# A change to a kernel

A Trainium2 kernel in raw Bass. Each change is traced through the code before it is run; then its result is given, and at the end why.

## The inputs

From the reference program:

~~~python
D_MODEL = 1024
BATCH = 1
SEQ = 512
DEPTH = 1
GRID_W = 64
CTX_LEN = 256
DN_HEADS = 4
DN_DK = 128
DN_DV = 128
DN_QK = DN_HEADS * DN_DK
DN_WIDTH = DN_HEADS * DN_DV
DN_CONV_DIM = 2 * DN_QK + DN_WIDTH
SHORT_CONV = 7
CHUNK = 64
CF_CH = 512
CF_K = 31
D_MIX = DN_WIDTH + CF_CH
OFF_Z = DN_CONV_DIM
OFF_BA = OFF_Z + DN_WIDTH
OFF_CF = OFF_BA + 4 * DN_HEADS
D_IN = OFF_CF + 2 * CF_CH
N_EXPERTS = 64
TOP_K = 6
N_GROUPS = 8
TOPK_GROUPS = 4
D_EXPERT = 256
D_SHARED = 256
ROUTED_SCALE = 2.5
MOE_BLOCK = 128
EPS = 1e-6
DEPTH_2 = 2
HEAD_DIM = 64
D_MIX_2 = D_MODEL
N_GH = 4
GROUP_W = N_GH * HEAD_DIM
IDX_HEADS = 8
IDX_DIM = 64
TOPK_MAX = 256
RET_THETA = 10000.0
GLA_DK = HEAD_DIM // 2
GLA_RANK = 16
GLA_TAU = 16.0
DIFF_DK = HEAD_DIM // 2
ROPE_THETA = 500000.0
ROPE_FRAC = 4
D_FF = 4 * D_MODEL
Q_BLOCK = 128
NEG_INF = -1e30
IN_COLS = sum(IN_SPLITS)
_drawn_inputs = setup_inputs
def setup_inputs(seed=0):
    out = dict(first_inputs(seed))
    for name, value in second_inputs(seed + 1).items():
        if name != "x":
            out[name + "_2"] = value
    return out
def setup_inputs(seed=0):
    import zlib
    import numpy as np
    out = dict(_drawn_inputs(seed))
    spreads = {}
    factors = {'c_ctx': 3.892,
     'dn_norm_g': 2.672,
     'cf_ln_g': 2.974,
     'cf_ln_b': 3.465,
     'attn_pre_g_2': 2.794,
     'attn_post_g_2': 5.723,
     'mlp_pre_g_2': 5.631,
     'mlp_post_g_2': 5.83,
     'gla_ba_2': 5.307,
     'lam_q1_2': 5.341,
     'lam_k1_2': 4.022,
     'lam_q2_2': 8.0,
     'lam_k2_2': 6.051,
     'head_norm_g_2': 5.362}
    for name, (base, spread) in spreads.items():
        noise = np.random.default_rng([zlib.crc32(name.encode()), seed]).standard_normal(out[name].shape)
        drawn = base * np.exp(spread * noise) if base else spread * noise
        out[name] = jnp.asarray(drawn.astype(out[name].dtype))
    for name, factor in factors.items():
        out[name] = (out[name] * factor).astype(out[name].dtype)
    return out
~~~

## The kernel

This version passes the check below. Parts that the changes do not touch are left out, as marked.

~~~python
from contextlib import ExitStack
import math
import numpy as np
import concourse.bass as bass
from concourse import mybir
F32 = mybir.dt.float32
I32 = mybir.dt.int32
U32 = mybir.dt.uint32
ACT = mybir.ActivationFunctionType
ALU = mybir.AluOpType
AX = mybir.AxisListType
P = 128
T = 512
NT = T // P
D = 1024
KD = D // P
# ... lines 17 to 30 left out
        self.sem = nc.alloc_semaphore(name)
        ctx.sems.append(self.sem)
        self.n = self.base = 0
    def up(self, by=1):
        self.n += by
        return by
# ... lines 37 to 42 left out
        self.nc, self.banks, self.ident = nc, banks, ident
        self.turned, self.copied = Signal(ctx, nc, name + "_turned"), Signal(ctx, nc, name + "_copied")
    def pe(self, blocks):
        n = self.turned.n
        if n >= len(self.banks):
            self.nc.tensor.wait_ge(self.copied.sem, n - len(self.banks) + 1)
        for src, bank_cols in blocks:
            mm = self.nc.tensor.transpose(self.banks[n % len(self.banks)][0:src.shape[1], bank_cols], src,
                                          self.ident[0:src.shape[0], 0:src.shape[0]])
        mm.then_inc(self.turned.sem, self.turned.up())
# ... lines 53 to 60 left out
        self.bank, self.ones, self.out = bank, ones, out
        self.halves = [(w.rearrange("(k p) n -> p k n", p=P)[:, :, c:c + self.HALF], cond)
                       for w, cond in jobs for c in range(0, w.shape[1], self.HALF)]
        self.tiles = len(self.halves) // 2
        self.loaded = [Signal(ctx, nc, f"{name}_loaded{r}") for r in range(len(slots))]
        self.step, self.scaled, self.reduced, self.copied = (
            Signal(ctx, nc, f"{name}_{s}") for s in ("step", "scaled", "reduced", "copied"))
        self.stored = [Signal(ctx, nc, f"{name}_stored{r}") for r in range(2)]
        self.given, self.product, self.copy = 0, 0, 0
# ... lines 70 to 108 left out
    def pe(self):
        n = self.product
        self.product += 1
        pe = self.nc.tensor
        pe.wait_ge(self.scaled.sem, 2 * (n + 1))
        if n >= 1:
            pe.wait_ge(self.copied.sem, n)
        pe.matmul(self.bank, self.ones, self.acc[n % 2], start=True, stop=True).then_inc(self.reduced.sem, self.reduced.up())
# ... lines 117 to 130 left out
class RowModulation:
# ... lines 132 to 136 left out
        self.tiles = len(self.parts)
        self.loaded = [Signal(ctx, nc, f"{name}_loaded{r}") for r in range(len(slots))]
        self.product, self.copied = Signal(ctx, nc, f"{name}_product"), Signal(ctx, nc, f"{name}_copied")
# ... lines 140 to 145 left out
    def pe(self, bank, half):
        n, pe, depth, width = self.product.n, self.nc.tensor, len(self.slots), self.COLS // self.GROUPS
        w, cond = self.slots[n % depth], self.parts[n][1]
        if half == 0:
            pe.wait_ge(self.loaded[n % depth].sem, 16 * (n // depth + 1))
            if n >= 1:
                pe.wait_ge(self.copied.sem, n)
        for k in range(half * KD // 2, (half + 1) * KD // 2):
            for g in range(self.GROUPS):
                mm = pe.matmul(bank[32 * g:32 * g + 1, 0:width], cond[:, k:k + 1], w[:, k, g * width:(g + 1) * width],
                               start=k == 0, stop=k == KD - 1)
        if half == 1:
            mm.then_inc(self.product.sem, self.product.up())
    def act(self, bank):
        n, act, width = self.copied.n, self.nc.scalar, self.COLS // self.GROUPS
        used = 32 * (self.GROUPS - 1) + 1
        act.wait_ge(self.product.sem, n + 1)
        if n >= 2:
            act.wait_ge(self.stored[n % 2].sem, 16 * (n // 2))
        act.activation(self.rows[n % 2][0:used, :], bank[0:used, 0:width], ACT.Copy).then_inc(self.copied.sem, self.copied.up())
# ... lines 166 to 168 left out
    def wait_stored(self, eng):
        for r in range(2):
            eng.wait_ge(self.stored[r].sem, 16 * (self.tiles // 2))
NC_ = 256
NCT = NC_ // P
TA = NC_ + T
NTA = TA // P
H1 = 4
TAPS = 7
PAD = TAPS // 2
A_COLS = (0, 512, 1024, 1536, 2048, 2064, 2576, 3088)
# ... lines 180 to 183 left out
V_MOD, V_GMIX, V_C, V_CC, V_CFB, V_CONV = 0, 16, 24, 32, 40, 44
# ... lines 185 to 187 left out
AK_ID, AK_TRI, AK_BLK, AK_HALF, AK_ONE, AK_EYE = (n * P for n in (0, 1, 3, 4, 6, 7))
# ... lines 189 to 212 left out
def mixers(nc, X, x_in, c, ctx_in, c_ctx, w_mod, b_mod, g_mix, w_in, w_out, conv_w, a_log, dt_bias, norm_g,
           cf_w, cf_b, cf_ln_g, cf_ln_b, c_2, mod_w_2, mod_later, consts):
    pe_, act_, dve_, pool_ = nc.tensor, nc.scalar, nc.vector, nc.gpsimd
    with Scope(nc) as ctx:
        def sb(name, cols, parts=P, dt=F32):
            return ctx.enter_context(nc.sbuf_tensor(f"{name}_a", [parts, cols], dt))
        def sig(name):
            return Signal(ctx, nc, f"{name}_a")
        CBW = TA + 4 * PAD
        COW = CBW - 2 * PAD
        AR = sb("arena", KD * TA + H1 * TA + 2 * CBW + 2 * COW)
        ring = sb("ring", 2 * 4096)
        K = sb("consts", AK_COLS)
        QK = sb("kT_qT", H1 * TA + H1 * T)
        TOK = sb("tok", 2 * NTA * 512)
        Z = sb("z", NT * 512)
        CFO = sb("cf_o", 8 * T + NT * 512)
        SQ = sb("squares", 2 * TA)
# ... lines 231 to 233 left out
        VR, VC = SQ, sb("vcols", 2 * P)
        MC = sb("modcols", 32)
        S = sb("small", 512)
        NG, LG, LB = sb("norm_g", P), sb("ln_g", 512), sb("ln_b", 512)
        PS = ctx.enter_context(nc.psum_tensor("ps_a", [P, 8, 512], F32))
        def part(tile, first, n, **k):
            v = tile[:, first:first + n]
            return v.rearrange("p (a b) -> p a b", **k) if k else v
        x3 = part(X, 0, NT * D, a=NT)
        c3 = part(Z, 0, NCT * D, a=NCT)
        xn = part(TOK, 0, NTA * D, a=NTA)
        hT = part(AR, 0, KD * TA, a=KD)
        vT = part(AR, KD * TA, H1 * TA, a=H1)
        o_ = (KD + H1) * TA
        cb = [part(AR, o_ + n * CBW, CBW) for n in range(2)]
        co = [part(AR, o_ + 2 * CBW + n * COW, COW) for n in range(2)]
        kT, qT = part(QK, 0, H1 * TA, a=H1), part(QK, H1 * TA, H1 * T, a=H1)
        ktok, vtok = part(TOK, 0, NTA * 512, a=NTA), part(TOK, NTA * 512, NTA * 512, a=NTA)
# ... lines 252 to 254 left out
        ident, ones = part(K, AK_ID, P), part(K, AK_ONE, P)
# ... lines 256 to 258 left out
        vc, vb = part(VC, 0, P), part(VC, P, P)
        mc = part(MC, 0, 32, b=2)
        ms, rs = S[:, 0:8], S[:, 8:16]
        COND = sb("cond", 48)
        cse_all, cse, cse2, csc, csc2 = COND[:, 0:24], COND[:, 0:16], COND[:, 16:24], COND[:, 24:40], COND[:, 40:48]
        csc_k = csc.rearrange("p (s k) -> p k s", s=2)
        own_v, own_a, own_g = sig("dve"), sig("act"), sig("pool")
        minus_half = S[:, 472:488]
        def heads4(a):
            return a.rearrange("p (h w) -> p h w", h=4)
        def rep(m, n=4):
            return m.rearrange("p (o w) -> p o w", o=1).to_broadcast([P, n, m.shape[1]])
        def cols(w, a, b):
# ... lines 272 to 281 stand in the diff
        taken, owed = [0], [False]
        def product(out, lhsT, rhs, start, stop):
            mm = pe_.matmul(out, lhsT, rhs, start=start, stop=stop)
            if owed[0]:
                owed[0] = False
                mm.then_inc(w_used.sem, w_used.up())
            return mm
        def slot(n):
            k, w = tiles[n].shape[1], tiles[n].shape[2]
# ... lines 291 to 296 stand in the diff
            n = taken[0]
            taken[0] += 1
            owed[0] = n > w_used.n
            pe_.wait_ge(w_loaded[slot_of[n]].sem, 16 * loads_of(n))
            return slot(n)
        ld_ident, ld_const, ld_x, ld_ctx, ld_vec, ld_gate, ld_bc = (sig(n) for n in ("ld_ident", "ld_const", "ld_x", "ld_ctx", "ld_vec", "ld_gate", "ld_bc"))
# ... lines 303 to 305 left out
        dtb, alog = S[:, 48:56], S[:, 56:64]
        def loads_sp(sp):
            sp.dma_start(K[:, AK_ID:AK_TRI], consts[:, AK_ID:AK_TRI]).then_inc(ld_ident.sem, ld_ident.up(16))
            sp.dma_start(x3, x_in.rearrange("(t p) d -> p t d", p=P)).then_inc(ld_x.sem, ld_x.up(16))
            sp.dma_start(c3, ctx_in.rearrange("(t p) d -> p t d", p=P)).then_inc(ld_ctx.sem, ld_ctx.up(16))
        def loads_act(act):
# ... lines 312 to 314 left out
            for r, src in ((V_MOD, b_mod[0:D]), (V_MOD + 8, b_mod[D:2 * D]), (V_GMIX, g_mix), (V_C, c), (V_CC, c_ctx), (V_CFB, cf_b)):
# ... lines 316 to 326 left out
        vec_turned, vec_cols, silu_e, silu = sig("vec_turned"), sig("vec_cols"), sig("silu_e"), sig("silu")
        ps_zero = sig("ps_zero")
        def cond_pe():
            pe_.wait_ge(ld_ident.sem, 16)
            pe_.wait_ge(ld_vec.sem, 16 * N_VEC)
            pe_.transpose(PS[:, 0, 0:P], VR[:, 0:P], ident)
            pe_.transpose(PS[:, 0, P:P + CB2 + 8], VR[0:CB2 + 8, P:2 * P], ident[0:CB2 + 8, 0:CB2 + 8]).then_inc(vec_turned.sem, vec_turned.up())
        def cond_act():
            act_.wait_ge(vec_cols.sem, 1)
# ... lines 336 to 342 stand in the diff
            dve_.tensor_scalar(cse_all, cse_all, 1.0, None, ALU.add).then_inc(own_v.sem, own_v.up())
            dve_.wait_ge(own_v.sem, own_v.n)
            dve_.reciprocal(cse_all, cse_all).then_inc(own_v.sem, own_v.up())
            dve_.wait_ge(own_v.sem, own_v.n)
            dve_.tensor_tensor(csc, cse, vc[:, V_C:V_C + 16], ALU.mult).then_inc(silu.sem, silu.up())
# ... lines 348 to 415 stand in the diff
        BEFORE_STATE = 0
        def later_halves(s):
            if s == 0:
# ... lines 419 to 423 left out
        p_mm, p_ev, cb_zero, conv, conv_silu = sig("p_mm"), sig("p_ev"), sig("cb_zero"), sig("conv"), sig("conv_silu")
        X0 = NC_ + 2 * PAD
        def spans(n):
# ... lines 427 to 444 stand in the diff
        def proj_act():
            def silu_of(n):
                act_.wait_ge(conv.sem, n + 1)
                b = co[n % 2]
                if n < 8:
                    act_.activation(dst(n)[:, 0:NC_], b[:, 0:NC_], ACT.Silu)
                    act_.activation(dst(n)[:, NC_:TA], b[:, X0:X0 + T], ACT.Silu).then_inc(conv_silu.sem, conv_silu.up())
# ... lines 452 to 471 stand in the diff
                    dve_.wait_ge(conv_silu.sem, n - 1)
                a = spans(n)
                b, o = cb[n % 2], co[n % 2][:, a:COW]
                chunk = (4 + n) % 12 if n < 8 else n - 8
                for j in range(TAPS):
                    tap = vc[:, V_CONV + 12 * j + chunk:V_CONV + 12 * j + chunk + 1]
                    src = b[:, a + j:COW + j]
                    if j == 0:
                        ins = dve_.tensor_scalar(o, src, tap, None, ALU.mult)
                    else:
                        ins = dve_.scalar_tensor_tensor(o, src, tap, o, ALU.mult, ALU.add)
                    signal = conv if j == TAPS - 1 else own_v
                    ins.then_inc(signal.sem, signal.up())
                    dve_.wait_ge(signal.sem, signal.n)
        z_mm, z_ev, ba_mm, ba_ev, cg_mm, ca_mm, cf_ev = (sig(n) for n in ("z_mm", "z_ev", "ba_mm", "ba_ev", "cg_mm", "ca_mm", "cf_ev"))
        ba_row, ba_rows, BAR = sig("ba_row"), sig("ba_rows"), SQ[:, 0:NC_]
        def glu_pe(signal, free):
            w = take()
            for cch in range(4):
                if free is not None:
                    pe_.wait_ge(free.sem, cch + 1)
                for k in range(KD):
                    mm = product(PS[:, 4 + cch, :], w[:, k, cch * P:(cch + 1) * P], hT[:, k, NC_:TA], start=k == 0, stop=k == KD - 1)
                mm.then_inc(signal.sem, signal.up())
        def ba_pe():
            w = take()
            pe_.wait_ge(l_ev.sem, 12)
            for k in range(KD):
                for j in range(NTA // 2):
                    mm = product(PS[32 * j:32 * j + 16, 0, 0:NC_], w[:, k, :], hT[:, k, j * NC_:(j + 1) * NC_], start=k == 0, stop=k == KD - 1)
            mm.then_inc(ba_mm.sem, ba_mm.up())
        def ba_turn_pe():
            pe_.wait_ge(ba_row.sem, 1)
            for half in range(2):
                mm = pe_.transpose(PS[:, 1, half * P:half * P + 80], BAR[0:80, half * P:(half + 1) * P], ident[0:80, 0:80])
            mm.then_inc(ba_rows.sem, ba_rows.up())
        def z_pe():
            w = take()
            for t in range(NT):
# ... lines 511 to 514 left out
                for k in range(KD):
                    mm = product(PS[:, 2 + t % 2, :], hT[:, k, NC_ + t * P:NC_ + (t + 1) * P], w[:, k, :], start=k == 0, stop=k == KD - 1)
                mm.then_inc(z_mm.sem, z_mm.up())
        def glu_act():
            for cch in range(4):
                act_.wait_ge(cg_mm.sem, 1 + cch)
                act_.activation(cy[:, cch, :], PS[:, 4 + cch, :], ACT.Sigmoid).then_inc(cf_ev.sem, cf_ev.up())
        def ba_act():
            act_.wait_ge(ba_mm.sem, 1)
            act_.activation(BAR[0:80, :], PS[0:80, 0, 0:NC_], ACT.Copy).then_inc(ba_row.sem, ba_row.up())
        def ba_rows_act():
            act_.wait_ge(ba_rows.sem, 1)
            ba_s = S[:, 64:160].rearrange("p (s d c) -> p s d c", s=NTA, d=2)
            for half in range(2):
                src = PS[:, 1, half * P:half * P + 96].rearrange("p (j c) -> p j c", c=32)[:, :, 0:8]
                act_.activation(ba_s[:, half::2, 0, :], src, ACT.Copy).then_inc(ba_ev.sem, ba_ev.up())
            for step in range(NTA):
                t = TILE_AT[1][step]
                at = t % 2 * P + t // 2 * 32 + 8
                act_.activation(ba_s[:, step, 1, :], PS[:, 1, at:at + 8], ACT.Copy).then_inc(ba_ev.sem, ba_ev.up())
# ... lines 535 to 539 left out
        def cf_product_dve(cch):
            dve_.wait_ge(cf_ev.sem, cch + 1)
            dve_.wait_ge(ca_mm.sem, cch + 1)
            y = cy[:, cch, :]
            dve_.tensor_tensor(y, y, PS[:, 4 + cch, :], ALU.mult).then_inc(cf_read.sem, cf_read.up())
            dve_.wait_ge(cf_read.sem, cf_read.n)
        def cf_conv_dve(cch):
            y, o = cy[:, cch, :], cc[:, cch, :]
            mid = GROWS - 1
            dve_.tensor_scalar(o, y, vb[:, mid * 4 + cch:mid * 4 + cch + 1], vc[:, V_CFB + cch:V_CFB + cch + 1], ALU.mult, ALU.add).then_inc(own_v.sem, own_v.up())
# ... lines 550 to 565 left out
        def squares_act():
            for m in range(8):
                act_.wait_ge(conv_silu.sem, m + 1 if m < 4 else m + 5)
                act_.activation(sqb[m], vec_of(m)[0], ACT.Square).then_inc(l_sq.sem, l_sq.up())
        def l2_act():
            for n in range(2):
                for m in range(4 * n, 4 * n + 4):
                    act_.wait_ge(l_mm.sem, m + 1)
                    _, pieces, bank = vec_of(m)
                    for j, (a, b) in enumerate(pieces):
                        act_.activation(sqb[m][:, a:b], PS[:, bank + j, 0:b - a], ACT.Ln, bias=EPS).then_inc(l_ev.sem, l_ev.up())
                act_.wait_ge(l_ev.sem, l_ev.n)
                act_.activation(sq_all[n], sq_all[n], ACT.Exp, scale=-0.5,
                                bias=0.0 if n == 0 else -0.5 * float(np.log(P))).then_inc(l_rs.sem, l_rs.up())
# ... lines 580 to 1049 left out
        def cf_copy_act():
            for t in range(NT):
                b = cfturn.bank(act_)
                act_.activation(cft[:, t, :], b, ACT.Copy, accum_out=mu[:, t:t + 1]).then_inc(cfturn.copied.sem, cfturn.copied.up())
        def cf_square_act():
            act_.wait_ge(cf_sum.sem, 1)
            for t in range(NT):
                act_.activation(cc[:, t, :], cft[:, t, :], ACT.Square, bias=mu[:, t:t + 1], accum_out=vr[:, t:t + 1]).then_inc(cf_sq.sem, cf_sq.up())
        def cf_root_act():
            act_.wait_ge(cf_sq.sem, NT)
            act_.activation(vr, vr, ACT.Ln, scale=1.0 / 512, bias=EPS).then_inc(own_a.sem, own_a.up())
            act_.wait_ge(own_a.sem, own_a.n)
            act_.activation(vr, vr, ACT.Exp, scale=-0.5).then_inc(cf_rs.sem, cf_rs.up())
# ... lines 1063 to 1099 left out
        def heads_dve():
# ... lines 1101 to 1110 left out
            for t in range(NT):
                for half in range(2):
                    c_ = slice(half * 512, (half + 1) * 512)
# ... lines 1114 to 1116 left out
                    dve_.tensor_tensor(tmp, PS[:, n % 4, :], GB[:, c_], ALU.mult).then_inc(own_v.sem, own_v.up())
                    dve_.wait_ge(own_v.sem, own_v.n)
                    dve_.tensor_tensor(x3[:, t, c_], x3[:, t, c_], tmp, ALU.add).then_inc(w_fin.sem, w_fin.up())
        def heads_out_act(k):
            turn = cturn_h if k >= 4 else dturn_h
            b = turn.bank(act_)
            act_.activation(heT[:, k, :], b, ACT.Copy).then_inc(turn.copied.sem, turn.copied.up())
        def heads_turn_pe(k):
            turn, src = (cturn_h, cft) if k >= 4 else (dturn_h, o3)
            turn.pe([(src[:, t, (k % 4) * P:(k % 4 + 1) * P], slice(t * P, (t + 1) * P)) for t in range(NT)])
# ... lines 1127 to 1139 left out
        def heads_pe():
            w = [take(), None]
            pe_.wait_ge(w_loaded[slot_of[taken[0]]].sem, 16 * loads_of(taken[0]))
            w[1] = slot(taken[0])
            def out_pe(n, k):
                t, half, c = n // 2, n % 2, (k + 4) % KD
                return product(PS[:, n % 4, :], heT[:, c, t * P:(t + 1) * P], w[c // 4][:, c % 4, half * 512:(half + 1) * 512],
# ... lines 1147 to 1159 left out
                    mm = out_pe(n, k)
                mm.then_inc(w_mm.sem, w_mm.up())
        block = ctx.enter_context(nc.Block())
        @block.sync
# ... lines 1164 to 1170 stand in the diff
                    later.load(sp, 0)
                    sp.wait_ge(z_mm.sem, NT)
                    for m in range(1, later.tiles):
# ... lines 1174 to 1180 stand in the diff
            for dst, src in ((GB, mod_later[0:D]), (GBB, b_mod[2 * D:3 * D])):
                sp.dma_start(dst[:, :], src.rearrange("(a n) -> a n", a=1).to_broadcast([P, D])).then_inc(ld_gate.sem, ld_gate.up(16))
        @block.gpsimd
        def _(pool):
            root_pool()
            heads_pool()
# ... lines 1187 to 1194 stand in the diff
            glu_pe(ca_mm, cf_ev)
            ba_pe()
            turn_kv_pe()
            ba_turn_pe()
            z_pe()
            delta_pe()
            heads_pe()
# ... lines 1202 to 1211 stand in the diff
            l2_act()
            ba_act()
            turned_kv_act()
            ba_rows_act()
# ... lines 1216 to 1219 left out
            z_act((2, 3))
            delta_act()
            heads_act()
            later.wait_stored(act)
# ... lines 1224 to 1232 stand in the diff
                cf_product_dve(cch)
                cf_conv_dve(cch)
            cf_product_dve(2)
            cf_product_dve(3)
# ... lines 1237 to 1247 left out
N_BIG, LOOPED, UNROLL, N_EARLY = 16, 2, 2, 3
EMPTY = 65536
N_PAIR = (NE - N_BIG) // 2
N_OVER = 32
N_HUGE = 2
N_STATIC = N_PAIR + N_BIG + N_HUGE - LOOPED
FIRST_OVER = N_PAIR + N_BIG + N_HUGE
# ... lines 1255 to 1258 left out
BK_ID, BK_STRICT, BK_ONES, BK_TOK, BK_IOTA = 0, P, 2 * P, 3 * P, 3 * P + NT
# ... lines 1260 to 1264 left out
def moe_constants():
# ... lines 1266 to 1276 left out
    first = np.maximum(N_EARLY - np.arange(NE), 0) * 1024.0
    c[0, BK_EARLY:BK_EARLY + NE] = first
    c[0:NE, BK_FIRST] = first
# ... lines 1280 to 1282 left out
def moe(nc, X, mod, b_mod, g_ffn, router_w, router_bias, w_gate, w_up, w_down, s_gate, s_up, s_down,
        g_final, consts, XN, tile_src, tile_dst, tile_loaded, first_vectors, vectors_loaded, unit, first_rs):
    pe_, act_, dve_, pool_ = nc.tensor, nc.scalar, nc.vector, nc.gpsimd
    h_rows = nc.dram_tensor("h_rows", [T, D], F32).ap()
    y_rows = nc.dram_tensor("y_rows", [T * 8, D], F32).ap()
    with Scope(nc) as ctx:
        def sb(name, cols, parts=P, dt=F32):
            return ctx.enter_context(nc.sbuf_tensor(f"{name}_m", [parts, cols], dt))
        def sig(name):
            return Signal(ctx, nc, f"{name}_m")
        HT = sb("hT", KD * T)
# ... lines 1294 to 1299 left out
        K = sb("consts", BK_COLS)
        VR, VC, MC = sb("vrows", P), sb("vcols", 64), sb("modcols", 16)
        S = sb("small", 64)
        SA, AT = sb("silu", 2 * DE), sb("aT", 2 * DE)
# ... lines 1304 to 1312 left out
        IDX, IDY = sb("index", RING_IO, dt=I32), sb("indexy", RING_IO, dt=I32)
        CI = sb("passes", CI_OVER + N_OVER, dt=I32)
        CF = sb("passesf", 4 + N_OVER)
        CB = sb("ranks", 16)
        OR, M2 = sb("order", NE), sb("rank_rows", 3 * NE + N_OVER + 1)
# ... lines 1318 to 1321 left out
        PS = ctx.enter_context(nc.psum_tensor("ps_m", [P, 8, 512], F32))
        x3 = X[:, :].rearrange("p (t d) -> p t d", t=NT)
        sh3 = SH[:, :].rearrange("p (t d) -> p t d", t=NT)
        xn = XN[:, :].rearrange("p (t d) -> p t d", t=NT)
        SQV = HT[:, 2 * D:4 * D]
        hT = HT[:, :].rearrange("p (k t) -> p k t", k=KD)
        rw = RW[:, :].rearrange("p (k e) -> p k e", k=KD)
        ident, strict, ones = K[:, BK_ID:BK_ID + P], K[:, BK_STRICT:BK_STRICT + P], K[:, BK_ONES:BK_ONES + P]
        ms, rs = S[:, 0:8], S[:, 8:12]
        minus_half = S[:, 40:44]
        own_v, own_a, own_g = sig("dve"), sig("act"), sig("pool")
# ... lines 1333 to 1341 left out
        vec_turned, vec_cols, mod_cols, gb_ready = sig("vec_turned"), sig("vec_cols"), sig("mod_cols"), sig("gb_ready")
        def vec_pe():
            pe_.wait_ge(ld_const.sem, 16)
            pe_.wait_ge(ld_vec.sem, 16 * 3)
            pe_.transpose(PS[:, 0, 0:40], VR[0:40, :], ident[0:40, 0:40]).then_inc(vec_turned.sem, vec_turned.up())
        def mod_dve():
            dve_.wait_ge(vec_turned.sem, 1)
            dve_.tensor_copy(VC[:, 0:40], PS[:, 0, 0:40]).then_inc(vec_cols.sem, vec_cols.up())
            dve_.wait_ge(vec_cols.sem, 1)
            dve_.tensor_tensor(MC[:, :], VC[:, 24:40], VC[:, 0:16], ALU.add).then_inc(own_v.sem, own_v.up())
            dve_.wait_ge(own_v.sem, own_v.n)
            dve_.scalar_tensor_tensor(MC[:, 8:16], MC[:, 8:16], 1.0, VC[:, 16:24], ALU.add, ALU.mult).then_inc(mod_cols.sem, mod_cols.up())
# ... lines 1354 to 1356 left out
        sq, rs_s, xn_s, fin_sq, fin_rs = sig("sq"), sig("rs"), sig("xn"), sig("fin_sq"), sig("fin_rs")
# ... lines 1358 to 1362 left out
        def norm_act():
            for t in range(2):
                act_.activation(HT[:, t * D:(t + 1) * D], x3[:, t, :], ACT.Square, accum_out=ms[:, t:t + 1]).then_inc(sq.sem, sq.up())
            act_.wait_ge(rs_s.sem, 1)
            for t in range(2, NT):
                act_.activation(xn[:, t, :], x3[:, t, :], ACT.Copy, scale=rs[:, t:t + 1]).then_inc(xn_a.sem, xn_a.up())
            act_.wait_ge(mod_cols.sem, 1)
            for k in range(1, KD, 2):
                bank = oturn.bank(act_)
                act_.activation(hT[:, k, :], bank, ACT.Identity, scale=MC[:, 8 + k:9 + k], bias=MC[:, k:k + 1]).then_inc(oturn.copied.sem, oturn.copied.up())
# ... lines 1373 to 1386 left out
        def norm_dve():
            dve_.wait_ge(rs_s.sem, 1)
            for t in range(2):
                dve_.tensor_scalar(xn[:, t, :], x3[:, t, :], rs[:, t:t + 1], None, ALU.mult).then_inc(xn_s.sem, xn_s.up())
            dve_.wait_ge(mod_cols.sem, 1)
            for k in range(0, KD, 2):
                bank = eturn.bank(dve_)
                dve_.tensor_scalar(hT[:, k, :], bank, MC[:, 8 + k:9 + k], MC[:, k:k + 1], ALU.mult, ALU.add).then_inc(eturn.copied.sem, eturn.copied.up())
# ... lines 1395 to 1478 left out
        cnt, above_n, ties, rank, big, cap, base, tmp, extra, nob, upto, jump, before, huge, behind = [CB[0:NE, n:n + 1] for n in range(15)]
        order_p = PS[:, 6, 64:64 + NE]
        base_row, cap_row, jump_row = [RS[:, n * NE:(n + 1) * NE].rearrange("p (o e) -> p o e", o=1).to_broadcast([P, NT, NE]) for n in range(3)]
        def ranks_dve():
# ... lines 1483 to 1489 left out
            V.scalar_tensor_tensor(JK[0:NE, NE:2 * NE], PS[0:NE, 0, 0:NE], cnt, K[0:NE, BK_ELOWER:BK_ELOWER + NE], ALU.is_equal, ALU.mult,
                                   accum_out=ties).then_inc(own_v.sem, own_v.up())
# ... lines 1492 to 1679 left out
        def single_passes(r):
            both = N_EARLY <= r < N_EARLY + N_HUGE
            first = N_PAIR + r + min(max(r - N_EARLY, 0), N_HUGE)
# ... lines 1683 to 1768 left out
        def pool_blocks():
# ... lines 1770 to 1800 left out
            first = FIRST_OVER - LOOPED
# ... lines 1802 to 2015 left out
        def combine_dve():
# ... lines 2017 to 2021 left out
            def scale(t):
# ... lines 2023 to 2030 left out
            for t in range(NT):
# ... lines 2032 to 2038 left out
                for half in range(2):
                    cols = slice(half * 512, (half + 1) * 512)
# ... lines 2041 to 2061 left out
        def combine_act():
            def next_square(t):
                act_.wait_ge(final_s.sem, t + 1)
                act_.activation(HT[:, t * D:(t + 1) * D], x3[:, t, :], ACT.Square, scale=1.0 / math.sqrt(D),
                                accum_out=nrm_ms[:, t:t + 1]).then_inc(nrm_sq.sem, nrm_sq.up())
# ... lines 2067 to 2086 left out
        def _(sp):
            def cols(w, a, b):
                return w.rearrange("(k p) n -> p k n", p=P)[:, :, a:b]
# ... lines 2090 to 2168 left out
PW = sum(b - a for a, b in SEGS)
# ... lines 2170 to 2210 left out
def layers(nc, X, x_out, c_2, positions, mods, next_mod_w, params, consts, first_ring, first_loaded, unit, VR, ld_vec, first_rs):
    pe_, act_, dve_, pool_ = nc.tensor, nc.scalar, nc.vector, nc.gpsimd
    NL = len(params)
    with Scope(nc) as ctx:
        signals = []
        def sb(name, cols, parts=P, dt=F32):
            return ctx.enter_context(nc.sbuf_tensor(f"{name}_l", [parts, cols], dt))
        def sig(name):
            signals.append(Signal(ctx, nc, f"{name}_l"))
            return signals[-1]
        HT = sb("hT", KD * T)
        AR = sb("arena", PW * NT + 12 * T)
        ring = sb("ring", (RING - 1) * 8 * 512)
        PN = sb("pT_notsel", 4096)
        SM = sb("work", 2048)
        K = sb("consts", K_COLS)
        GR = sb("gates", D)
        CS = sb("cossin", 2 * NT * NFREQ)
        VC = sb("vcols", R_ALL)
        MC = sb("modcols", 32)
        GL = sb("gla", 3 * T)
        S = sb("small", 304)
# ... lines 2233 to 2236 left out
        PS = ctx.enter_context(nc.psum_tensor("ps_l", [P, 8, 512], F32))
        x3 = X[:, :].rearrange("p (t d) -> p t d", t=NT)
        hT = HT[:, :].rearrange("p (k t) -> p k t", k=KD)
        proj = AR[:, 0:PW * NT].rearrange("p (t c) -> p t c", t=NT)
        TB = AR[:, PW * NT:PW * NT + 12 * T].rearrange("p (b t) -> p b t", b=12)
        xn = PN[:, :].rearrange("p (t d) -> p t d", t=NT)
# ... lines 2243 to 2249 left out
        ident = unit[:, :]
# ... lines 2251 to 2272 left out
        own_v = own_dve[0]
        def cols(w, a, b):
            return w.rearrange("(k p) n -> p k n", p=P)[:, :, a:b]
# ... lines 2276 to 2285 left out
        tiles = [t for p in params for t in tiles_of(p)]
# ... lines 2287 to 2289 left out
        w_used = sig("w_used")
# ... lines 2291 to 2296 left out
        def take(hold=False):
            n = taken[0]
            taken[0] += 1
            if not hold:
                owed[0] = n - w_used.n
            pe_.wait_ge(w_loaded[n % RING].sem, 16 * (n // RING + 1))
            return slot(n)
        def product(out, lhsT, rhs, start, stop, **group):
            mm = pe_.matmul(out, lhsT, rhs, start=start, stop=stop, **group)
            if owed[0]:
                owed[0] -= 1
                mm.then_inc(w_used.sem, w_used.up())
            return mm
# ... lines 2310 to 2335 left out
        vec_turned, vec_cols, silu_e, silu = sig("vec_turned"), sig("vec_cols"), sig("silu_e"), sig("silu")
        mod_cols, gates_ready = sig("mod_cols"), sig("gates_ready")
# ... lines 2338 to 2426 left out
        class Normed:
# ... lines 2428 to 2431 left out
            def squares(self, t, ready=None, value=None):
                if ready is not None:
                    act_.wait_ge(ready.sem, value)
                act_.activation(SM[:, 1024:2048], x3[:, t, :], ACT.Square, scale=1.0 / math.sqrt(D),
                                accum_out=ms_n[:, t:t + 1]).then_inc(self.sq.sem, self.sq.up())
# ... lines 2437 to 2446 left out
            def pe(self, t):
                pe_.wait_ge(self.xn.sem, self.xn.at(t + 1))
                for half in range(2):
                    for k in range(4):
                        c = (4 * half + k) * P
                        mm = pe_.transpose(PS[:, 2 * t + half, k * P:(k + 1) * P], xn[:, t, c:c + P], ident)
                    mm.then_inc(self.turned.sem, self.turned.up())
            def low_act(self, t):
                act_.wait_ge(mod_cols.sem, mod_cols.at(2))
                act_.wait_ge(self.turned.sem, self.turned.at(2 * t + 1))
                for k in range(4):
                    act_.activation(hT[:, k, t * P:(t + 1) * P], PS[:, 2 * t, k * P:(k + 1) * P], ACT.Identity,
                                    scale=MC[:, self.scale + k:self.scale + k + 1], bias=MC[:, self.shift + k:self.shift + k + 1]).then_inc(self.low.sem, self.low.up())
# ... lines 2460 to 2468 left out
        class Back:
# ... lines 2470 to 2480 left out
            def squares(self, t):
                act_.wait_ge(self.mm.sem, self.mm.at(t + 1))
                for half in range(2):
                    n = 2 * t + half
                    act_.activation(SM[:, half * 512:half * 512 + 512], PS[:, n, :], ACT.Square, scale=1.0 / math.sqrt(D),
                                    accum_out=ms_b[:, n:n + 1]).then_inc(self.sq.sem, self.sq.up())
# ... lines 2487 to 3912 left out
def program(nc, a, out, consts_a, consts_b, consts_c):
    with ExitStack() as ctx:
        X = ctx.enter_context(nc.sbuf_tensor("x", [P, NT * D], F32))
# ... lines 3916 to 3926 left out
        unit = ctx.enter_context(nc.sbuf_tensor("unit", [P, P], F32))
# ... lines 3928 to 3930 left out
        first_tile = params[0]["w_in"].rearrange("(k p) n -> p k n", p=P)[:, :, SEGS[0][0]:SEGS[0][1]]
# ... lines 3932 to 3949 left out
~~~

## The check

Each version is built for the chip and then run in the instruction-level simulator with its race detector on. The run must end, and the outputs must be finite and agree with the reference within bounds. A version can fail by a data race, a semaphore race, a deadlock, NaN or inf, wrong values, a read of memory that it has not written, or a refusal by the build. The simulator fills memory that was never written with NaN and refuses most reads of bytes that still belong to an earlier tile. The race detector takes semaphore waits and drains, with what follows from them, as order. Queue order serves between TensorE's matmuls and transposes, except in the row-tile case below; on another engine it does not order a compute instruction's write after an earlier compute instruction's read, whatever the distance. It also counts as data races, when nothing orders them, two engines on one PSUM bank and 32-partition quadrant, reads included; two matmuls from different row tiles of one tiling mode into one bank and quadrant; and two Pool instructions in which different Q7 cores both read or both write the same 16 partitions, the cores being counted from each operand's start partition. A wait on an engine's compute instruction covers its earlier compute instructions. Most reads of SBUF or PSUM bytes last written under another tensor's name are refused, padding included.

## Change 1, to the kernel above

~~~diff
--- before.py
+++ after.py
@@ -272,10 +272,13 @@
             return w.rearrange("(k p) n -> p k n", p=P)[:, :, a:b]
         W_Q, W_K, W_V, W_Z, W_BA, W_CA, W_CG = range(7)
         order = (W_K, W_V, W_Q, W_CG, W_CA, W_BA, W_Z)
-        tiles = [cols(w_mod, t * 512, (t + 1) * 512) for t in range(4)]
-        tiles += [cols(w_in, A_COLS[n], A_COLS[n + 1]) for n in order]
+        MOD_SCALE, MOD_SHIFT = (2, 3), (0, 1)
+        FIRST_IN = len(MOD_SCALE)
+        inputs = [cols(w_in, A_COLS[n], A_COLS[n + 1]) for n in order]
+        tiles = [cols(w_mod, t * 512, (t + 1) * 512) for t in MOD_SCALE] + inputs[:1]
+        tiles += [cols(w_mod, t * 512, (t + 1) * 512) for t in MOD_SHIFT] + inputs[1:]
         tiles += [w_out[m * 512:(m + 1) * 512, :].rearrange("(k p) n -> p k n", p=P) for m in range(2)]
-        slot_of = [2, 3, 4, 1] + [n % 2 for n in range(len(tiles) - 4)]
+        slot_of = [4, 1, 0, 2, 3] + [(n + 1) % 2 for n in range(len(tiles) - 5)]
         before = [max([m for m in range(n) if slot_of[m] == slot_of[n]], default=None) for n in range(len(tiles))]
         w_loaded = [sig(f"w_loaded{r}") for r in range(5)]
         w_used = sig("w_used")
@@ -291,6 +294,8 @@
             r = slot_of[n]
             tile = (ring[:, 0:4096], ring[:, 4096:8192], QK[:, 0:4096], CFO[:, 0:4096], AR[:, KD * TA:KD * TA + 4096])[r]
             return tile[:, 0:k * w].rearrange("p (k n) -> p k n", k=k)
+        def free_at(n):
+            return n + 1 if n != FIRST_IN else n + 1 + len(MOD_SHIFT)
         def loads_of(n):
             return slot_of[:n + 1].count(slot_of[n])
         def take():
@@ -336,7 +341,7 @@
             act_.activation(cse2, vb[:, CB2:CB2 + 8], ACT.Exp, scale=-1.0)
             act_.activation(cse, vc[:, V_C:V_C + 16], ACT.Exp, scale=-1.0).then_inc(silu_e.sem, silu_e.up())
         def cond_dve():
-            dve_.memset(PS[:, 4:8, 0:P], 0.0).then_inc(ps_zero.sem, ps_zero.up())
+            dve_.memset(PS[:, 1, :], 0.0).then_inc(ps_zero.sem, ps_zero.up())
             dve_.wait_ge(vec_turned.sem, 1)
             dve_.tensor_copy(VC[:, 0:P + CB2 + 8], PS[:, 0, 0:P + CB2 + 8]).then_inc(vec_cols.sem, vec_cols.up())
             dve_.wait_ge(silu_e.sem, 1)
@@ -348,68 +353,101 @@
             dve_.tensor_tensor(csc2, cse2, vb[:, CB2:CB2 + 8], ALU.mult).then_inc(silu.sem, silu.up())
         mod_mm, mod_rows, mod_turned, mod_cols = sig("mod_mm"), sig("mod_rows"), sig("mod_turned"), sig("mod_cols")
         MR = part(CFO, 8 * T, NT * 512)
-        def mod_pe():
-            pe_.wait_ge(silu.sem, 1)
-            pe_.wait_ge(ps_zero.sem, 1)
-            for t in range(4):
-                w = take()
-                for k in range(KD):
-                    for g in range(4):
-                        mm = product(PS[32 * g:32 * g + 2, 4 + t, 0:P], csc_k[:, k, :], w[:, k, g * P:(g + 1) * P], start=k == 0, stop=k == KD - 1)
-                mm.then_inc(mod_mm.sem, mod_mm.up())
-            for t in range(4):
-                pe_.wait_ge(mod_rows.sem, t + 1)
-                mm = pe_.transpose(PS[:, 1, t * P:t * P + 98], MR[0:98, t * P:(t + 1) * P], ident[0:98, 0:98])
+        def mod_tile_pe(t):
+            w = take()
+            for k in range(KD):
+                for g in range(4):
+                    mm = product(PS[32 * g:32 * g + 2, 1, t * P:(t + 1) * P], csc_k[:, k, :], w[:, k, g * P:(g + 1) * P], start=k == 0, stop=k == KD - 1)
+            mm.then_inc(mod_mm.sem, mod_mm.up())
+        def mod_turn_pe(ts):
+            for t in ts:
+                n = (MOD_SCALE + MOD_SHIFT).index(t)
+                pe_.wait_ge(mod_rows.sem, n + 1)
+                mm = pe_.transpose(PS[:, 0, t * P:t * P + 98], MR[0:98, t * P:(t + 1) * P], ident[0:98, 0:98])
             mm.then_inc(mod_turned.sem, mod_turned.up())
-        def mod_act():
-            for t in range(4):
-                act_.wait_ge(mod_mm.sem, t + 1)
-                act_.activation(MR[0:98, t * P:(t + 1) * P], PS[0:98, 4 + t, 0:P], ACT.Copy).then_inc(mod_rows.sem, mod_rows.up())
-        def mod_dve():
+        def mod_act(ts):
+            for t in ts:
+                n = (MOD_SCALE + MOD_SHIFT).index(t)
+                act_.wait_ge(mod_mm.sem, n + 1)
+                act_.activation(MR[0:98, t * P:(t + 1) * P], PS[0:98, 1, t * P:(t + 1) * P], ACT.Copy).then_inc(mod_rows.sem, mod_rows.up())
+        mod_ps = PS[:, 0, :].rearrange("p (a b) -> p a b", b=32)[:, :, 0:2]
+        def vec_pair(first):
+            return vc[:, first:first + 8].rearrange("p (a b) -> p a b", b=1).to_broadcast([P, 8, 2])
+        def scale_dve():
             dve_.wait_ge(mod_turned.sem, 1)
-            ps = PS[:, 1, :].rearrange("p (a b) -> p a b", b=32)[:, :, 0:2]
-            b16 = vc[:, V_MOD:V_MOD + 16].rearrange("p (a b) -> p a b", b=1).to_broadcast([P, 16, 2])
-            g8 = vc[:, V_GMIX:V_GMIX + 8].rearrange("p (a b) -> p a b", b=1).to_broadcast([P, 8, 2])
-            dve_.tensor_tensor(mc, ps, b16, ALU.add).then_inc(own_v.sem, own_v.up())
-            dve_.wait_ge(own_v.sem, own_v.n)
-            dve_.scalar_tensor_tensor(mc[:, 8:16, :], mc[:, 8:16, :], 1.0, g8, ALU.add, ALU.mult).then_inc(mod_cols.sem, mod_cols.up())
-        sq, rs_s, xn_s = sig("sq"), sig("rs"), sig("xn")
+            dve_.tensor_tensor(mc[:, 8:16, :], mod_ps[:, 8:16, :], vec_pair(V_MOD + 8), ALU.add).then_inc(own_v.sem, own_v.up())
+            dve_.wait_ge(own_v.sem, own_v.n)
+            dve_.scalar_tensor_tensor(mc[:, 8:16, :], mc[:, 8:16, :], 1.0, vec_pair(V_GMIX), ALU.add, ALU.mult).then_inc(mod_cols.sem, mod_cols.up())
+        def shift_dve():
+            dve_.wait_ge(mod_turned.sem, 2)
+            dve_.tensor_tensor(mc[:, 0:8, :], mod_ps[:, 0:8, :], vec_pair(V_MOD), ALU.add).then_inc(mod_cols.sem, mod_cols.up())
+            dve_.wait_ge(mod_cols.sem, 2)
+            dve_.wait_ge(first_x.sem, 1)
+            for k in range(KD):
+                x = hT[:, k, NC_:TA]
+                dve_.tensor_scalar(x, x, mc[:, k, 0:1], None, ALU.add).then_inc(x_shifted.sem, x_shifted.up())
+        def shift_act():
+            act_.wait_ge(mod_cols.sem, 2)
+            act_.wait_ge(first_c.sem, 1)
+            for k in range(KD):
+                c_ = hT[:, k, 0:NC_]
+                act_.activation(c_, c_, ACT.Identity, bias=mc[:, k, 1:2]).then_inc(c_shifted.sem, c_shifted.up())
+        sq, c_sq, rs_s, x_norm, c_norm = sig("sq"), sig("c_sq"), sig("rs"), sig("xn"), sig("cn")
+        x_scaled, c_scaled, x_shifted, c_shifted, first_x, first_c = (
+            sig(n) for n in ("x_scaled", "c_scaled", "x_shifted", "c_shifted", "first_x", "first_c"))
         xturn = Turn(nc, ctx, "xturn_a", [PS[:, b, :] for b in (6, 7)], ident)
         cturn = Turn(nc, ctx, "cturn_a", [PS[:, b, :] for b in (4, 5)], ident)
-        def square_act():
-            act_.wait_ge(ld_ctx.sem, 16)
+        def squares_x_act(tiles_):
             act_.wait_ge(ld_x.sem, 16)
-            for t in range(NTA):
-                src = c3[:, t, :] if t < NCT else x3[:, t - NCT, :]
-                act_.activation(AR[:, t * D:(t + 1) * D], src, ACT.Square, accum_out=ms[:, t:t + 1]).then_inc(sq.sem, sq.up())
+            for t in tiles_:
+                act_.activation(AR[:, (NCT + t) * D:(NCT + t + 1) * D], x3[:, t, :], ACT.Square,
+                                accum_out=ms[:, NCT + t:NCT + t + 1]).then_inc(sq.sem, sq.up())
+        def squares_c_dve():
+            dve_.wait_ge(ld_ctx.sem, 16)
+            for t in range(NCT):
+                dve_.tensor_tensor_reduce(AR[:, t * D:(t + 1) * D], c3[:, t, :], c3[:, t, :], 1.0, 0.0, ALU.mult, ALU.add,
+                                          ms[:, t:t + 1]).then_inc(c_sq.sem, c_sq.up())
         def root_pool():
             pool_.memset(minus_half, -0.5).then_inc(own_g.sem, own_g.up())
-            pool_.wait_ge(sq.sem, NTA)
+            pool_.wait_ge(c_sq.sem, NCT)
+            pool_.wait_ge(sq.sem, NT)
             pool_.tensor_scalar(rs[:, 0:NTA], ms[:, 0:NTA], 1.0 / D, EPS, ALU.mult, ALU.add).then_inc(own_g.sem, own_g.up())
             pool_.wait_ge(own_g.sem, own_g.n)
             pool_.tensor_tensor(rs[:, 0:NTA], rs[:, 0:NTA], minus_half[:, 0:NTA], ALU.pow).then_inc(rs_s.sem, rs_s.up())
-        def norm_act():
-            act_.wait_ge(mod_cols.sem, 1)
+        def norm_c_act():
+            act_.wait_ge(rs_s.sem, 1)
+            for t in range(NCT):
+                act_.activation(xn[:, t, :], c3[:, t, :], ACT.Copy, scale=rs[:, t:t + 1]).then_inc(c_norm.sem, c_norm.up())
+        def norm_x_dve():
+            dve_.wait_ge(rs_s.sem, 1)
+            for t in range(NT):
+                dve_.tensor_scalar(xn[:, NCT + t, :], x3[:, t, :], rs[:, NCT + t:NCT + t + 1], None, ALU.mult).then_inc(x_norm.sem, x_norm.up())
+        def turned_act():
             for k in range(KD):
                 bank = cturn.bank(act_)
-                act_.activation(hT[:, k, 0:NC_], bank[:, 0:NC_], ACT.Identity, scale=mc[:, 8 + k, 1:2], bias=mc[:, k, 1:2]).then_inc(cturn.copied.sem, cturn.copied.up())
-        def norm_dve():
-            dve_.wait_ge(rs_s.sem, 1)
-            for t in range(NTA):
-                src = c3[:, t, :] if t < NCT else x3[:, t - NCT, :]
-                dve_.tensor_scalar(xn[:, t, :], src, rs[:, t:t + 1], None, ALU.mult).then_inc(xn_s.sem, xn_s.up())
+                act_.activation(hT[:, k, 0:NC_], bank[:, 0:NC_], ACT.Copy).then_inc(cturn.copied.sem, cturn.copied.up())
         def turned_dve():
-            dve_.wait_ge(mod_cols.sem, 1)
             for k in range(KD):
                 bank = xturn.bank(dve_)
-                dve_.tensor_scalar(hT[:, k, NC_:TA], bank, mc[:, 8 + k, 0:1], mc[:, k, 0:1], ALU.mult, ALU.add).then_inc(xturn.copied.sem, xturn.copied.up())
+                dve_.tensor_copy(hT[:, k, NC_:TA], bank).then_inc(xturn.copied.sem, xturn.copied.up())
+        def scaled_dve():
+            dve_.wait_ge(mod_cols.sem, 1)
+            dve_.wait_ge(xturn.copied.sem, KD)
+            for k in range(KD):
+                x = hT[:, k, NC_:TA]
+                dve_.tensor_scalar(x, x, mc[:, 8 + k, 0:1], None, ALU.mult).then_inc(x_scaled.sem, x_scaled.up())
+        def scaled_act():
+            act_.wait_ge(mod_cols.sem, 1)
+            act_.wait_ge(cturn.copied.sem, KD)
+            for k in range(KD):
+                c_ = hT[:, k, 0:NC_]
+                act_.activation(c_, c_, ACT.Copy, scale=mc[:, 8 + k, 1:2]).then_inc(c_scaled.sem, c_scaled.up())
         def norm_pe():
-            pe_.wait_ge(xn_s.sem, NTA)
+            pe_.wait_ge(x_norm.sem, NT)
+            pe_.wait_ge(c_norm.sem, NCT)
             for k in range(KD):
+                xturn.pe([(xn[:, NCT + t, k * P:(k + 1) * P], slice(t * P, (t + 1) * P)) for t in range(NT)])
                 cturn.pe([(xn[:, t, k * P:(k + 1) * P], slice(t * P, (t + 1) * P)) for t in range(NCT)])
-                xturn.pe([(xn[:, NCT + t, k * P:(k + 1) * P], slice(t * P, (t + 1) * P)) for t in range(NT)])
-            pe_.wait_ge(xturn.copied.sem, KD)
-            pe_.wait_ge(cturn.copied.sem, KD)
         later = RowModulation(nc, ctx, "later_a", [(w_mod[:, 2 * D:6 * D], csc[:, 0:8]), (mod_w_2, csc2)],
                            [ring[:, r * 4096:(r + 1) * 4096].rearrange("p (k n) -> p k n", k=KD) for r in (1, 0)],
                            [SQ[:, 1088 + r * P:1088 + (r + 1) * P] for r in range(2)], mod_later)
@@ -427,18 +465,48 @@
             return X0 if n >= 8 else 0
         def copies(n):
             return 2 * (n + 1) if n < 8 else n + 9
+        bias_mm, bias_ev = sig("bias_mm"), sig("bias_ev")
+        first_bias = S[:, 488:490]
+        X_BANK, C_BANK = (2, 0), (3, 1)
+        BIAS_BANK = 6
+        def proj_x_pe(n, w):
+            cch = n % 4
+            if n >= 2:
+                pe_.wait_ge(p_ev.sem, copies(n - 2))
+            for k in range(KD):
+                if n < 2:
+                    ready = (x_scaled, x_shifted)[n]
+                    pe_.wait_ge(ready.sem, k + 1)
+                mm = product(PS[:, X_BANK[n % 2], :], w[:, k, cch * P:(cch + 1) * P], hT[:, k, NC_:TA], start=k == 0, stop=k == KD - 1)
+            return mm
+        def proj_c_pe(n, w, ks=range(KD)):
+            cch = n % 4
+            for k in ks:
+                if n < 2:
+                    ready = (c_scaled, c_shifted)[n]
+                    pe_.wait_ge(ready.sem, k + 1)
+                mm = product(PS[:, C_BANK[n % 2], 0:NC_], w[:, k, cch * P:(cch + 1) * P], hT[:, k, 0:NC_], start=k == 0, stop=k == KD - 1)
+            return mm
+        def proj_first_pe(w):
+            proj_x_pe(0, w).then_inc(first_x.sem, first_x.up())
+            for t in MOD_SHIFT:
+                mod_tile_pe(t)
+            proj_c_pe(0, w, range(0, KD // 2))
+            mod_turn_pe(MOD_SHIFT)
+            proj_c_pe(0, w, range(KD // 2, KD)).then_inc(first_c.sem, first_c.up())
+            pe_.wait_ge(mod_cols.sem, 2)
+            for k in range(KD):
+                mm = pe_.matmul(PS[:, BIAS_BANK, 0:2], w[:, k, 0:P], mc[:, k, :], start=k == 0, stop=k == KD - 1)
+            mm.then_inc(bias_mm.sem, bias_mm.up())
         def proj_pe():
-            for n in range(12):
+            w = take()
+            proj_first_pe(w)
+            for n in range(1, 12):
                 if n % 4 == 0:
                     w = take()
-                cch = n % 4
-                if n >= 2:
-                    pe_.wait_ge(p_ev.sem, copies(n - 2))
-                for k in range(KD):
-                    mm = product(PS[:, (n % 2) * 2, :], w[:, k, cch * P:(cch + 1) * P], hT[:, k, NC_:TA], start=k == 0, stop=k == KD - 1)
+                mm = proj_x_pe(n, w)
                 if n < 8:
-                    for k in range(KD):
-                        mm = product(PS[:, (n % 2) * 2 + 1, 0:NC_], w[:, k, cch * P:(cch + 1) * P], hT[:, k, 0:NC_], start=k == 0, stop=k == KD - 1)
+                    mm = proj_c_pe(n, w)
                 mm.then_inc(p_mm.sem, p_mm.up())
         def dst(n):
             return (kT, vT, qT)[n // 4][:, n % 4, :]
@@ -452,20 +520,30 @@
                 else:
                     act_.activation(dst(n), b[:, X0:X0 + T], ACT.Silu).then_inc(conv_silu.sem, conv_silu.up())
             act_.wait_ge(cb_zero.sem, 2)
+            act_.wait_ge(bias_mm.sem, 1)
+            act_.activation(first_bias, PS[:, BIAS_BANK, 0:2], ACT.Copy).then_inc(bias_ev.sem, bias_ev.up())
+            act_.wait_ge(bias_ev.sem, 1)
             for n in range(12):
-                act_.wait_ge(p_mm.sem, n + 1)
+                if n >= 1:
+                    act_.wait_ge(p_mm.sem, n)
                 if n >= 2:
                     act_.wait_ge(conv.sem, n - 1)
-                b = cb[n % 2]
-                act_.activation(b[:, X0 + PAD:X0 + PAD + T], PS[:, (n % 2) * 2, :], ACT.Copy).then_inc(p_ev.sem, p_ev.up())
-                if n < 8:
-                    act_.activation(b[:, PAD:PAD + NC_], PS[:, (n % 2) * 2 + 1, 0:NC_], ACT.Copy).then_inc(p_ev.sem, p_ev.up())
+                x_to, c_to = cb[n % 2][:, X0 + PAD:X0 + PAD + T], cb[n % 2][:, PAD:PAD + NC_]
+                x_from, c_from = PS[:, X_BANK[n % 2], :], PS[:, C_BANK[n % 2], 0:NC_]
+                if n == 0:
+                    act_.activation(x_to, x_from, ACT.Identity, bias=first_bias[:, 0:1]).then_inc(p_ev.sem, p_ev.up())
+                    act_.activation(c_to, c_from, ACT.Identity, bias=first_bias[:, 1:2]).then_inc(p_ev.sem, p_ev.up())
+                else:
+                    act_.activation(x_to, x_from, ACT.Copy).then_inc(p_ev.sem, p_ev.up())
+                    if n < 8:
+                        act_.activation(c_to, c_from, ACT.Copy).then_inc(p_ev.sem, p_ev.up())
                 if n >= 1:
                     silu_of(n - 1)
             silu_of(11)
-        def proj_dve():
+        def conv_zero_dve():
             for n in range(2):
                 dve_.memset(cb[n], 0.0).then_inc(cb_zero.sem, cb_zero.up())
+        def proj_dve():
             for n in range(12):
                 dve_.wait_ge(p_ev.sem, copies(n))
                 if n >= 2:
@@ -1164,7 +1242,7 @@
         def _(sp):
             loads_sp(sp)
             for n in range(len(tiles)):
-                if n == 4:
+                if n == FIRST_IN + 1 + len(MOD_SHIFT):
                     sp.dma_start(K[:, AK_TRI:AK_COLS], consts[:, AK_TRI:AK_COLS]).then_inc(ld_const.sem, ld_const.up(16))
                 if n == len(tiles) - 2:
                     sp.wait_ge(w_used.sem, 10)
@@ -1174,7 +1252,7 @@
                         later.load(sp, m)
                     sp.wait_ge(later.product.sem, later.tiles)
                 if before[n] is not None and n < len(tiles) - 2:
-                    sp.wait_ge(w_used.sem, before[n] + 1)
+                    sp.wait_ge(w_used.sem, free_at(before[n]))
                 sp.dma_start(slot(n), tiles[n]).then_inc(w_loaded[slot_of[n]].sem, w_loaded[slot_of[n]].up(16))
             for r in range(2):
                 sp.wait_ge(later.stored[r].sem, 16)
@@ -1187,8 +1265,12 @@
         @block.tensor
         def _(pe):
             cond_pe()
-            mod_pe()
+            pe_.wait_ge(silu.sem, 1)
+            pe_.wait_ge(ps_zero.sem, 1)
+            mod_tile_pe(MOD_SCALE[0])
             norm_pe()
+            mod_tile_pe(MOD_SCALE[1])
+            mod_turn_pe(MOD_SCALE)
             proj_pe()
             glu_pe(cg_mm, None)
             l2_pe()
@@ -1202,10 +1284,16 @@
         @block.scalar
         def _(act):
             loads_act(act)
+            squares_x_act((0, 1))
             cond_act()
-            square_act()
-            mod_act()
-            norm_act()
+            squares_x_act((2, 3))
+            norm_c_act()
+            mod_act(MOD_SCALE[:1])
+            turned_act()
+            mod_act(MOD_SCALE[1:])
+            scaled_act()
+            mod_act(MOD_SHIFT)
+            shift_act()
             proj_act()
             squares_act()
             glu_act()
@@ -1224,9 +1312,13 @@
         @block.vector
         def _(dve):
             cond_dve()
-            norm_dve()
-            mod_dve()
+            squares_c_dve()
+            norm_x_dve()
             turned_dve()
+            scale_dve()
+            scaled_dve()
+            conv_zero_dve()
+            shift_dve()
             proj_dve()
             l2_dve()
             for cch in range(2):
~~~

### Trace

1. The hunks in diff order.
   - Tiles become [scale 2, scale 3, K, shift 0, shift 1, V, Q, CG, CA, BA, Z, out0, out1]; `slot_of` is [4,1,0,2,3,1,0,1,0,1,0,1,0].
   - `free_at` is new, for the ring waits on `w_used`.
   - The `ps_zero` memset moves from banks 4:8 to bank 1.
   - The mod products go to bank 1 at columns t*P; the turns go to bank 0. Norm, scale and shift are separated, with new signals `c_sq`, `x_scaled`, `c_scaled`, `x_shifted`, `c_shifted`, `first_x`, `first_c`.
   - Projection uses banks X (2,0) and C (3,1), with a bias product in bank 6.
   - Copies of chunk 0 add `first_bias` = S[488:490]; `conv_zero_dve` is split out.
   - The SP, PE, ACT and DVE programs are reordered.

2. Ring slots: can a load overwrite a tile in use? `owed[0] = n > w_used.n` makes the first product of tile n raise `w_used` to n. K is n=2, and its first product gives 2. The shift tiles give 3 and 4 while K is still live; V gives 5.
   - Load 5 (slot 1) waits for `free_at(1)`=2, the first K product, so scale 3 is finished.
   - Load 6 (slot 0) waits for `free_at(2)`=2+1+2=5. V's first product follows chunks 0 to 3 and the bias product, so K is finished.
   - Loads 7 to 10 wait for 6, 7, 8, 9. Load 11 keeps its wait for 10, with BA in slot 1 and Z in slot 0, as the tile list gives.
   Loads 0 to 4 have no `before`, so nothing on SP holds the shift tiles back.

3. Does slot 4 meet other arena users? It covers AR 6144 to 10240. The squares end at 6*1024=6144. `cb[0]` starts at 9216, and its memset in `conv_zero_dve` follows `scale_dve`, which waits for `mod_turned` 1, an instruction behind both scale tiles on PE. The overlap is ordered. Slots 2 and 3 (QK, CFO[0:4096]) are written by other code only after the first convolution. MR starts at CFO 4096, beyond slot 3.

4. Norm path. `root_pool` waits for `c_sq` 2 and `sq` 4, so all six columns of `ms` exist before they are read. Both normalisers wait for `rs_s`, and `norm_pe` waits for `x_norm` 4 and `c_norm` 2. The turned copies overwrite square scratch in AR; `rs_s` covers both squaring engines. S[488:490] lies beside `minus_half` 472:488 and inside 512 columns. The `tensor_tensor_reduce` operands are same-partition SBUF; its builder lines are not printed.

5. In-place updates: does a shift overwrite hT while PE reads it? `shift_dve` waits for `first_x` 1, raised on the last of the eight x products. `shift_act` waits for `first_c` 1, raised after the second half of the context products. `proj_x_pe(1)` and `proj_c_pe(1)` wait for the shifted counts per k. The scale copies wait for the `copied` counts of 8. All are ordered.

6. Deadlock: PE's `mod_turn_pe(MOD_SHIFT)` needs `mod_rows` 4, from ACT after `scaled_act`, which needs `mod_cols` 1, from DVE after `mod_turned` 1. PE issued that before `proj_pe`. `shift_dve` needs `first_x` and `mod_turned` 2, and PE reaches both without `x_shifted`. No cycle appears.

7. Bank 0: `mod_turn_pe(MOD_SHIFT)` writes it while `scale_dve` could read it? PE has waited for `x_scaled`, which follows that read on DVE. Then n=1 x products write bank 0, after PE's wait for `mod_cols` 2, which covers the shift read. Bias bank 6 was last read by `turned_dve`, which `x_scaled` covers.

8. Bank 1, scale tiles. Previously each tile had its own bank, `PS[32 * g:32 * g + 2, 4 + t, 0:P]`; now all four share bank 1. Does ACT's read of t=2 (`mod_mm` ≥ 1) meet PE's writing of t=3? Between them stands `norm_pe`, whose `cturn.pe` from its third call waits for `copied`, raised by ACT in `turned_act`, after `mod_act(MOD_SCALE[:1])`. A wait on an ACT compute instruction covers its earlier compute instructions, so this pair is ordered. ACT's read of t=3 raises `mod_rows` 2, and `mod_turn_pe(MOD_SCALE)` waits for that before the shift tiles. Closed.

9. Bank 1, shift tiles. PE runs
   `for t in MOD_SHIFT: mod_tile_pe(t)`.
   Trip t=0 writes bank 1 columns 0:128 at partitions 0, 32, 64, 96 (two rows each) and raises `mod_mm` to 3. Trip t=1 takes tile 4, waits only for its load (`w_loaded[3]` ≥ 16), and writes columns 128:256 in the same bank and the same four quadrants. ACT in `mod_act(MOD_SHIFT)` computes n = (2,3,0,1).index(0) = 2, waits for `mod_mm` ≥ 3, and reads `PS[0:98, 1, 0:128]`, which touches quadrants 0 to 3. Is that read ordered with trip t=1?
   - ACT after PE would need `mod_mm` 4; ACT waits for 3.
   - PE after ACT would need `mod_rows` 3; PE first waits for it in `mod_turn_pe(MOD_SHIFT)`, after trip t=1 and the first half of the context products.
   - PE's `x_scaled` waits lie before trip t=0 and come from DVE; `c_scaled` waits come after trip t=1.
   - ACT's earlier waits (`mod_cols` 1, `cturn.copied` 8) concern earlier work.
   Nothing orders them. The columns are disjoint, but the Trainium skill's PSUM page states that a TensorE write and a ScalarE read in one bank and 32-partition quadrant collide even at disjoint columns.

10. The timing does not hide it. Tile 4's load has no wait in front on SP, and ACT is released by the very increment after which PE goes on to trip t=1. ACT's read of t=1 waits for `mod_mm` 4 and is ordered against both tiles, and n=1's context products in bank 1 come after PE's `mod_rows` 4.

11. The forecast is a data race on bank 1 between ACT's copy of shift tile 0 and PE's products for shift tile 1. It lacks an order on every schedule. Slots, in-place updates, counts and waits elsewhere close, and nothing printed gives an earlier failure.

Verdict before the run: it fails with a data race (chance of passing: 4 in 100).

### Result

The version failed with a data race.

~~~text
PsumBankConflict: PSUM bank conflict (core 0): Activation READ(ps_a) and the earlier PE WRITE(ps_a) both use PSUM bank 1, partitions 0-31, and nothing orders them: the earlier instruction is PE instruction #169 and engine Activation is only synchronized with PE instructions through #156.
Prior Instruction I-339 :  PE Matmult out=[dt.float32@ps_a_set+640:[[4096, 2], [1, 128]]] in=[dt.float32@cf_o_a_set+1536:[[6144, 128], [1, 128]], dt.float32@cond_a_set+27:[[48, 128], [8, 2]]] start_tensor_calc=False stop_tensor_calc=False tile_size=(128, 32) tile_position=(0, 0) 
Current Instruction I-3675 : ACT Activation wait:S[mod_mm_a]>=3 out=[dt.float32@cf_o_a_set+4096:[[6144, 98], [1, 128]]] in=[dt.float32@ps_a_set+512:[[4096, 98], [1, 128]], 0, 1, 0] func=ActivationFunctionType.Copy  update:S[mod_rows_a]++1
~~~

## Trying a fix

Step 9 found this fault: ACT's copy of shift tile 0, waiting for `mod_mm_a` ≥ 3, meets PE #169 of the next tile on bank 1, with order only through #156. ACT must wait for the last tile of its call, which leaves PE unheld between tiles.

~~~diff
--- before.py
+++ after.py
@@ -367,7 +367,6 @@
             mm.then_inc(mod_turned.sem, mod_turned.up())
         def mod_act(ts):
+            act_.wait_ge(mod_mm.sem, (MOD_SCALE + MOD_SHIFT).index(ts[-1]) + 1)
             for t in ts:
-                n = (MOD_SCALE + MOD_SHIFT).index(t)
-                act_.wait_ge(mod_mm.sem, n + 1)
                 act_.activation(MR[0:98, t * P:(t + 1) * P], PS[0:98, 1, t * P:(t + 1) * P], ACT.Copy).then_inc(mod_rows.sem, mod_rows.up())
         mod_ps = PS[:, 0, :].rearrange("p (a b) -> p a b", b=32)[:, :, 0:2]
~~~

The three calls now wait for 1, 2 and 4. At 4 both shift tiles are written; PE's next bank 1 writes, the context products of n=1, follow its wait for `mod_rows` 4. No cycle arises, since PE reaches `mod_mm` 4 without any shift row. Columns and values stay. The remaining risk is a second fault in left-out lines, such as later users of banks 0 to 3, hidden by this early stop. Chance of passing: 88 in 100.

The patched version passed the check.

The run confirms that with ACT's shift copies held until `mod_mm` 4 the race is gone, and that no left-out line hid a second fault that the check finds; the patched version was not run on a chip. The patch cures the fault. It gives up the overlap of ACT's copy of shift tile 0 with PE's products for tile 1. With ACT's old wait per tile kept, a PE wait for `mod_rows` 3 between the two shift tiles would also serve; beside the patch it would deadlock, since ACT then waits for `mod_mm` 4 before it raises `mod_rows` to 3.

## Why change 1 failed

The rule is from the check and the Trainium skill's PSUM page: two engines in one bank and 32-partition quadrant collide even at disjoint columns. Before the change each tile had its own bank, `4 + t`, so ACT could copy one tile while PE wrote the next. By that page a chip that overlaps them raises `PSUM_COLLISION` and reads can be wrong; not run there.

The trace in hindsight. The forecast was right. Step 9 decided it, and step 8 holds as well. No second fault showed. Step 3's claim that slots 2 and 3 are written "only after the first convolution" rests partly on left-out lines, and step 4 notes that the builder lines of `tensor_tensor_reduce` are not printed. The patched version passes with both of those parts unchanged, so the check objects to neither.

To carry over. When products that each had a PSUM bank are packed into columns of one bank, check for every pair of tiles that share a 32-partition quadrant, not only successive ones, that the producing engine waits for the other engine's read of the earlier tile before it writes the later one, or that this read waits for the later tile's last product, because disjoint columns do not separate them.
